# A change to a kernel

A Trainium2 kernel in Tile. Each change is traced through the code before it is run; then its result is given, and at the end why.

## The inputs

From the reference program:

~~~python
D_MODEL = 1024
BATCH = 1
SEQ = 256
DEPTH = 2
HEAD_DIM = 64
A_HEADS = 4
DILATED_PATTERNS = ((128, 1), (512, 4), (2048, 16))
WIN_BLOCK = 64
B_HEADS = 8
MLA_Q_LORA = 384
MLA_KV_LORA = 256
MLA_NOPE = 64
MLA_ROPE = 32
MLA_V = 64
ROPE_THETA = 10000.0
C_HEADS = 4
DIFF_QK = 32
DIFF_V = 64
D_FF = 2816
QUERY_BLOCK = 128
EPS = 1e-6
NEG_INF = -1e30
A_COLS = 3 * A_HEADS * HEAD_DIM
B_COLS = MLA_Q_LORA + MLA_KV_LORA + MLA_ROPE
C_COLS = 2 * (C_HEADS * 2 * DIFF_QK) + C_HEADS * DIFF_V
N_IN = A_COLS + B_COLS + C_COLS
D_MIX = A_HEADS * HEAD_DIM + B_HEADS * MLA_V + C_HEADS * DIFF_V
DEPTH_2 = 1
M_HEADS = 4
M_HEAD_DIM = D_MODEL // (2 * M_HEADS)
M_CHUNK = 64
CONV_W = 4
A_HEADS_2 = 8
A_KV_GROUPS = 2
A_HPG = A_HEADS_2 // A_KV_GROUPS
A_HEAD_DIM = D_MODEL // (2 * A_HEADS_2)
CMP_BLOCK = 32
CMP_STRIDE = 16
SEL_BLOCK = 64
SEL_TOP_N = 16
WINDOW = 512
Q_BLOCK = 128
FORCED_BONUS = 1e3
NUM_BUCKETS = 32
MAX_DISTANCE = 128
N_EXPERTS = 32
TOP_K = 4
D_EXPERT = D_MODEL
def setup_inputs(seed=0):
    out = dict(first_inputs(seed))
    for name, value in second_inputs(seed + 1).items():
        if name != "x":
            out[name + "_2"] = value
    return out
def setup_inputs(seed=0):
    import zlib
    import numpy as np
    out = dict(_drawn_inputs(seed))
    spreads = {}
    factors = {'mla_q_norm': 3.483,
     'mla_kv_norm': 4.462,
     'g_post_ffn_2': 4.032,
     'pos_cmp_k_2': 8.0,
     'b_up_2': 8.0,
     'b_down_2': 8.0}
    for name, (base, spread) in spreads.items():
        noise = np.random.default_rng([zlib.crc32(name.encode()), seed]).standard_normal(out[name].shape)
        drawn = base * np.exp(spread * noise) if base else spread * noise
        out[name] = __import__('jax').numpy.asarray(drawn.astype(out[name].dtype))
    for name, factor in factors.items():
        out[name] = (out[name] * factor).astype(out[name].dtype)
    return out
~~~

## The kernel

This version passes the check below. Parts that the changes do not touch are left out, as marked.

~~~python
import math
from contextlib import ExitStack, contextmanager, nullcontext
import numpy as np
import concourse.bass as bass
import concourse.tile as tile
from concourse import mybir
F32 = mybir.dt.float32
F32R = mybir.dt.float32r
I32 = mybir.dt.int32
U32 = mybir.dt.uint32
BF16 = mybir.dt.bfloat16
AF = mybir.ActivationFunctionType
ALU = mybir.AluOpType
AX = mybir.AxisListType
PSUM = bass.MemoryType.PSUM
P = 128
S = 256
D = 1024
KD = D // P
# ... lines 20 to 28 left out
NE = 32
TOP_K = 4
CAP = 64
RING = 22
SLOTS = (2, 3, 13, 0, 1, 16, 15, 17, 4, 12, 14, 11, 5, 10, 6, 7, 18, 21, 19, 20, 8, 9)
WB = (8, 0, 2, 8)
TAKEN = 1000.0
# ... lines 36 to 55 left out
    tiles = [b[:, i * P:(i + 1) * P] for i in range(5)]
# ... lines 57 to 77 left out
def _mix2_pieces(w, w_out):
# ... lines 79 to 82 left out
    col = lambda m, i: m[:, i * P:(i + 1) * P]
    pair = lambda m, j: np.concatenate([m[:, 64 * j:64 * j + 64], m[:, 64 * (4 + j):64 * (4 + j) + 64]], 1)
    tiles = [kc, vc, ks, kw] + [pair(qa, j) for j in range(4)]
# ... lines 86 to 88 left out
        out.append(_pad(np.concatenate([_pad(nat[k], 320) for k in g], 1), UNIT))
# ... lines 90 to 92 left out
    out += [_t(col(om, i)) for i in range(4)]
    mix = [w_out[k * P:(k + 1) * P] for k in range(4)]
    mix += [np.concatenate([w_out[512 + 64 * h:576 + 64 * h] for h in (j, 4 + j)], 0) for j in range(4)]
    for k in WO2_ORDER:
        out.append(mix[k])
# ... lines 98 to 100 left out
def _consts2():
    p = np.arange(P)
    tri = (p[:, None] <= p[None, :]).astype(np.float32)
    causal = np.where(p[None, :] <= p[:, None], 0.0, -1e30).astype(np.float32)
    u = np.arange(GW)
    d = 255 - u
    n = np.maximum(d, 0)
    nf = np.maximum(n, 1).astype(np.float32)
    lg = np.log(nf / np.float32(16)) / np.float32(math.log(128 / 16)) * np.float32(16)
    big = np.minimum(16 + lg.astype(np.int32), 31)
    b = np.where(n < 16, n, big)
    oh = np.zeros((P, GW), np.float32)
    oh[b[d >= 0], u[d >= 0]] = 1.0
    oh[32, u[d < 0]] = 1.0
    return np.ascontiguousarray(np.concatenate([tri, causal, oh], 1))
GW = 528
# ... lines 117 to 131 stand in the diff
    key = iota.copy()
# ... lines 133 to 150 stand in the diff
    return np.concatenate([u, d], 1).reshape(NE * 12, P, CHUNK)
def _pack(pieces):
    w = np.concatenate(pieces, 1)
    n = w.shape[1]
    return [np.ascontiguousarray(w[:, i:min(i + CHUNK, n)]).reshape(-1) for i in range(0, n, CHUNK)]
FFN_COLS = (2 * KF * KD + KD * KF) * P
MIX_COLS = (14 * 8 + 8 * 4 + 8 * 3 + 4 * 2 + 2 * 4 + 8 * 8) * P
def _consts():
    t = np.arange(S)
    off = t[None, :] - t[:, None]
    c = (np.abs(off) <= 64).astype(np.float32)
    for d in (4, 16):
        c += ((off % d == 0) & (np.abs(off) <= 64 * d)).astype(np.float32)
    far = np.where(c > 0, 0.0, 1e34).astype(np.float32)
    lay = lambda m: m.reshape(2, P, S).transpose(1, 0, 2).reshape(P, 2 * S)
    p = np.arange(P)
    inv = (10000.0 ** (-(p % 16).astype(np.float64) / 16)).astype(np.float32)
    sgn = np.where(p % 32 < 16, -1.0, 1.0).astype(np.float32)
    halves = np.stack([(p < 64), (p >= 64)], 1).astype(np.float32)
    scale = np.stack([np.where(p < 64, -0.25, -1.0), np.where(p < 64, -4.0, -16.0) * 32.0 ** -0.5], 1)
    return np.concatenate([lay(c), lay(far), inv[:, None], sgn[:, None], halves, scale,
                           np.eye(P, dtype=np.float32)], 1).astype(np.float32)
C_MULT, C_FAR, C_INV, C_SGN, C_HALF, C_SCALE, C_N, C_ID = 0, 512, 1024, 1025, 1026, 1028, 1030, 1030
BIG = 3e38
def quads(t):
    return t.rearrange("p (a b) -> p a b", a=4)
class Weights:
    def __init__(self, nc, tc, ctx, flat, raw_bufs, unit_bufs, ahead):
# ... lines 179 to 181 left out
        self.rows = ctx.enter_context(tc.tile_pool(name="rrow", bufs=3))
# ... lines 183 to 193 left out
    def add(self, cols, extra=()):
        first = len(self.units)
# ... lines 196 to 215 left out
    def load(self, upto, between=lambda: None):
        while self.nd < min(upto, len(self.chunks)):
            src, off, w = self.chunks[self.nd]
            t = self.rp.tile([P, CHUNK], F32, tag="wraw", name="wraw")
            src = src[off:off + P * w].rearrange("(p c) -> p c", p=P)
            if self.nd == 0:
                for a, b in zip(FIRST, FIRST[1:]):
                    self.nc.sync.dma_start(t[:, a:b], src[:, a:b])
                    between()
            else:
                self.nc.sync.dma_start(t[:, :w], src)
            self.raw[self.nd] = t
            self.nd += 1
# ... lines 229 to 241 left out
    def get(self, first, col, width):
        u = first + col // UNIT
        self.split(u + 1 + self.ahead)
        for k in [k for k in self.hl if k < u - self.keep]:
            self.hl.pop(k)
        o = col % UNIT
        hi, lo = self.hl[u]
        return hi[:, o:o + width], lo[:, o:o + width]
class Kernel:
    def __init__(self, nc, tc, ctx, ins, outs):
        self.nc, self.tc, self.ctx, self.ins, self.outs = nc, tc, ctx, ins, outs
        self.const = ctx.enter_context(tc.tile_pool(name="const", bufs=1))
# ... lines 254 to 261 left out
    def sc(self):
        return self.psc.tile([P, 512], F32, tag="sc", name="sc")
    def pt(self):
        return self.ppt.tile([P, 512], F32, tag="pt", name="pt")
    def pv(self):
        return self.ppv.tile([P, 512], F32, tag="pv", name="pv")
# ... lines 268 to 288 left out
    def rows(self, ps, y, cols):
# ... lines 290 to 311 left out
        ps = self.pv()
# ... lines 313 to 324 left out
    def ffn(self, l, n, first, next_gain, ada=None, hooks={}, last=False):
        nc, W = self.nc, self.W
        with ExitStack() as ctx:
            hp = ctx.enter_context(self.tc.tile_pool(name=f"ffn{l}{n}", bufs=1, reuse_waits="tile"))
# ... lines 329 to 342 left out
            def gate(f):
# ... lines 344 to 404 left out
        ps = self.pt()
# ... lines 406 to 428 left out
    def in_place(self):
        last = {}
# ... lines 431 to 437 left out
    def ordered(self):
        traced = self.nc.cur_bb.bb.instructions
        last = traced[-1]
        yield
        traced = self.nc.cur_bb.bb.instructions
        before = {}
# ... lines 444 to 533 left out
    def mixer(self, l, first, next_gain):
# ... lines 535 to 538 left out
        mp = ctx.enter_context(self.tc.tile_pool(name=f"mix{l}", bufs=1, reuse_waits="tile"))
        pp = ctx.enter_context(self.tc.tile_pool(name=f"prob{l}", bufs=4, reuse_waits="tile"))
# ... lines 541 to 546 left out
        def proj(i, ps=None, ks=range(KD)):
# ... lines 548 to 579 left out
        def norm_c(y):
# ... lines 581 to 584 left out
            r2 = mp.tile([P, 2], F32, name="r2")
# ... lines 586 to 612 left out
        def proj_qk(i, name, scale, c=1.0):
# ... lines 614 to 768 left out
        ps = [proj(i, None, range(KD - 1)) for i in range(2)]
# ... lines 770 to 853 left out
    def tables2(self, tp):
        nc, v, g = self.nc, self.nc.vector, self.nc.gpsimd
        ins = self.ins
# ... lines 857 to 872 left out
        def row(h):
# ... lines 874 to 899 left out
        nc, v, ins = self.nc, self.nc.vector, self.ins
        self.btab_dram = self.tc.dram_tile([96, 3, D], BF16, name="btab_dram")
# ... lines 902 to 918 left out
    def mixer2(self, first):
# ... lines 920 to 922 left out
        pp = ctx.enter_context(self.tc.tile_pool(name="pr2", bufs=3, reuse_waits="tile"))
        mp = ctx.enter_context(self.tc.tile_pool(name="mx2", bufs=1, reuse_waits="tile"))
# ... lines 925 to 932 left out
        ins = self.ins
# ... lines 934 to 943 left out
        sg = mp.tile([P, 2, 24], F32, name="sg")
# ... lines 945 to 953 left out
        bias = [mp.tile([P, n, 416], F32, name=f"bias{n}") for n in (5, 3)]
# ... lines 955 to 973 left out
        ps = self.pv()
# ... lines 975 to 1036 left out
        def natural(off, n, stride, dst):
            ps = [self.acc(), self.acc()]
            for k in range(KD):
                w = W.get(first, off(k), n)
                for t in range(2):
                    xs = slice(t * P, (t + 1) * P)
# ... lines 1043 to 1117 left out
        def mscore(h):
# ... lines 1119 to 1123 left out
            for b, s in ((0, slice(0, P)), (1, slice(P, 3 * P))):
                v.scalar_tensor_tensor(e[:, s], ps[:, s], 128.0 ** -0.5, e[:, s], ALU.mult, ALU.mult,
                                       accum_out=den[:, b, h:h + 1])
# ... lines 1127 to 1133 left out
        def mout(h):
            pt = self.pt()
# ... lines 1136 to 1140 left out
            nc.tensor.matmul(ps[:, 0:S], vm[:, 0, h * P:(h + 1) * P], w[:, 0:S], start=True, stop=False,
                             skip_group_check=True)
            nc.tensor.matmul(ps[:, P:S], vm[:, 1, h * P:(h + 1) * P], w[:, S:3 * P], start=False, stop=True,
                             skip_group_check=True)
# ... lines 1145 to 1147 left out
        def ascore(h):
            g, j = h // 4, h % 4
            rows = slice(64 * g, 64 * g + 64)
# ... lines 1151 to 1179 left out
        def atrans(parts):
            c0, c1, s0, s1, w0, w1 = parts
            pt = self.pt()
            for i, b in enumerate((s0, s1[:, 0:P], w0, w1[:, 0:P])):
                nc.tensor.transpose(pt[:, i * P:(i + 1) * P], b, self.ident)
            a = pp.tile([P, 1024], F32, tag="at", name="at")
            nc.scalar.copy(a[:, 0:512], pt)
            pt = self.pv()
# ... lines 1188 to 1194 left out
        def aout(j, ta):
            ps = self.sc()
            for n in range(5):
                for g in range(2):
# ... lines 1199 to 1201 left out
                    lhs, rhs, o = ((vs[:, 0], a[:, 0:S], 0), (vw[:, 0], a[:, S:2 * S], 0),
                                   (vct[:, g], a[0:16, 768:1024], 0), (vs[:, 1], a[:, 512:640], P),
                                   (vw[:, 1], a[:, 640:768], P))[n]
                    nc.tensor.matmul(ps[64 * g:64 * g + 64, o:S], lhs, rhs, start=n == 0, stop=n == 4,
                                     skip_group_check=True)
            put(4 + j, ps[:, 0:S])
        def gain_rows():
            gcol = self.tiny.tile([P, KD], F32, tag="gcol", name="gcol", bufs=1)
            v.tensor_tensor(gcol, self.modc[:, 16:24], self.g2[:, 1], ALU.mult)
            steps = []
# ... lines 1212 to 1224 left out
        def to_natural():
            for t in range(2):
                for h in range(2):
                    xs = self.x[:, 4 * h:4 * h + 4, t * P:(t + 1) * P]
# ... lines 1229 to 1255 left out
        with self.in_place():
            steps = gain_rows()
# ... lines 1258 to 1266 left out
        pr = {0: ascore(0)}
        proj_qk(0)
        proj_qk(1)
        pr[4] = ascore(4)
# ... lines 1271 to 1274 left out
        pr[1] = ascore(1)
# ... lines 1276 to 1278 left out
        pr[5] = ascore(5)
# ... lines 1280 to 1291 left out
        pr[2] = ascore(2)
        aout(1, (t0, t1))
        wo_k(0)
        pr[6] = ascore(6)
# ... lines 1296 to 1298 left out
        pr[3] = ascore(3)
# ... lines 1300 to 1302 left out
        pr[7] = ascore(7)
# ... lines 1304 to 1317 left out
        def out_y(t, hs):
            for h in hs:
# ... lines 1320 to 1322 left out
                sq = nc.scalar.activation(self.sc(), wo[t, h], AF.Square, accum_out=ss[:, 2 * t, h:h + 1])
                v.tensor_tensor(yg[:, t, f], wo[t, h], gcol_row[:, f], ALU.mult)
            return sq
        def out_x(t, r):
            for h in range(2):
                xs = self.x[:, 4 * h:4 * h + 4, t * P:(t + 1) * P]
                v.scalar_tensor_tensor(xs, quads(yg[:, t, h * 512:h * 512 + 512]), r, xs, ALU.mult, ALU.add)
        def square_x(t):
            for h in range(2):
                xs = self.x[:, 4 * h:4 * h + 4, t * P:(t + 1) * P]
                sq = nc.scalar.activation(quads(self.sc()), xs, AF.Square, accum_out=ss[:, 1 + 2 * t, h:h + 1])
# ... lines 1334 to 1340 left out
        with self.tc.issue_after(sq.ins):
            square_x(0)
        out_x(1, r)
        self.r2 = [self.natural_rstd(ss[:, 1:2], "r20")]
        self.last_square = square_x(1)
        self.r2.append(self.natural_rstd(ss[:, 3:4], "r21"))
# ... lines 1347 to 1360 stand in the diff
        self.wr = pool.tile([P, KD, NE], F32, name="wr")
# ... lines 1362 to 1374 stand in the diff
        self.block = pool.tile([P, P], F32, tag="block", name="block")
        nc.scalar.dma_start(self.block, ins["consts3"][:, M_BLOCK:M_BLOCK + P])
    def router_consts(self, tmp):
        nc, v = self.nc, self.nc.vector
        v.scalar_tensor_tensor(self.acol2, self.modc[:, 32:40], 1.0, self.g2[:, 2], ALU.add, ALU.mult)
        tmp = tmp.rearrange("p a b -> p (a b)")
        t, s = tmp[:, 0:KD * NE], tmp[:, KD * NE:KD * NE + NE]
        wide = lambda c: c.unsqueeze(2).to_broadcast([P, KD, NE])
        v.tensor_tensor(t.rearrange("p (j e) -> p j e", j=KD), self.wr, wide(self.modc[:, 24:32]), ALU.mult)
        v.tensor_reduce(s, t.rearrange("p (j e) -> p e j", j=KD), AX.X, ALU.add)
        ps = self.pv()
        nc.tensor.matmul(ps[:, 0:NE], self.ones, s, start=True, stop=True)
        v.tensor_tensor(self.brc, ps[:, 0:NE], self.brc, ALU.add)
        v.tensor_tensor(self.wr, self.wr, wide(self.acol2), ALU.mult)
    def busy(self, n):
        ps = self.pt()
        for _ in range(n):
            m = self.nc.tensor.matmul(ps, self.ones_b[0:96], self.btab[:, 0, 0:512], start=True, stop=True)
            self.tc.keep_in_program_order(m)
    def moe_head(self, mp, first_group):
        nc, v, ins, tiny = self.nc, self.nc.vector, self.ins, self.tiny
        both = [mp.tile([P, 2, 2, NE], F32, name=f"both{i}") for i in range(2)]
# ... lines 1397 to 1403 stand in the diff
            xT = tp.tile([P, KD, S], F32, name="xT")
            lg = tp.tile([P, 2, NE], F32, name="lg")
            top = tp.tile([P, 2, 8], F32, name="top")
            idx = tp.tile([P, 2, 8], U32, name="idx")
            fx = tp.tile([P, 2, 8], F32, name="fx")
            hot = tp.tile([P, 2, 4, NE], F32, name="hot")
            M = tp.tile([P, 2, NE], BF16, name="M")
            lp = self.pv()
            for t in range(2):
                pair = [self.acc(), self.acc()]
                for j in range(KD):
                    nc.tensor.transpose(pair[j // 4][:, j % 4 * P:(j % 4 + 1) * P], self.x[:, j, t * P:(t + 1) * P], self.ident)
                with self.tc.issue_after(self.last_square) if t else nullcontext():
                    for h in range(2):
                        nc.scalar.copy(xT[:, 4 * h:4 * h + 4, t * P:(t + 1) * P], quads(pair[h]))
# ... lines 1419 to 1423 left out
                v.scalar_tensor_tensor(lg[:, t], lp[:, t * NE:(t + 1) * NE], self.r2[t], self.brc, ALU.mult, ALU.add)
# ... lines 1425 to 1440 left out
            for o in self.out[0] + self.out[1]:
                self.tc.keep_in_program_order(nc.tensor.matmul(o, zero, self.ones_b[0:1, 0:1].to_broadcast([1, 512]), start=True,
                                                               stop=True, skip_group_check=True))
            v.scalar_tensor_tensor(self.pos, M, TAKEN, ps[:, 0:2 * NE].rearrange("p (t e) -> p t e", t=2), ALU.mult,
# ... lines 1445 to 1447 left out
            junk = tp.tile([P, NE], F32, name="junk")
            col = tp.tile([P, 3], F32, name="col")
            v.scalar_tensor_tensor(krow, ps[:, 2 * NE:3 * NE], float(NE), self.key, ALU.mult, ALU.subtract)
            v.scalar_tensor_tensor(junk, krow, 1.0, self.bsel, ALU.mult, ALU.mult, accum_out=col[:, 0:1])
            v.scalar_tensor_tensor(junk, krow, col[:, 0:1], self.ones[:, 0:NE], ALU.is_gt, ALU.mult, accum_out=col[:, 1:2])
            v.tensor_scalar(self.ssel, self.rank, col[:, 1:2], None, ALU.is_equal)
            qs = self.pv()
            nc.tensor.matmul(qs[0:1, 0:NE], self.ecol[0:NE], self.ssel[0:NE], start=True, stop=True)
# ... lines 1456 to 1468 stand in the diff
            nm = tp.tile([P, 2], F32, name="nm")
            sm = tp.tile([P, 2], F32, name="smx")
            v.tensor_scalar(nm, top[:, :, 0], -1.0, None, ALU.mult)
            for t in range(2):
                nc.scalar.activation(g4[:, t], top[:, t, 0:4], AF.Exp, bias=nm[:, t:t + 1], accum_out=sm[:, t:t + 1])
            nc.scalar.activation(nm, nm, AF.Sigmoid)
            v.reciprocal(sm, sm)
            for t in range(2):
                v.tensor_scalar(g4[:, t], g4[:, t], sm[:, t:t + 1], None, ALU.mult)
                v.tensor_tensor(hot[:, t], hot[:, t], g4[:, t].unsqueeze(2).to_broadcast([P, 4, NE]), ALU.mult)
                v.tensor_reduce(self.gate[:, t], hot[:, t].rearrange("p k e -> p e k"), AX.X, ALU.add)
            flat = [b.rearrange("p a t e -> p (a t e)") for b in both]
            mv = tp.tile([P, P], F32, name="mv")
            v.tensor_tensor(mv.rearrange("p (k e) -> p k e", k=4), self.block.rearrange("p (k e) -> p k e", k=4),
                            self.ssel.unsqueeze(1).to_broadcast([P, 4, NE]), ALU.mult)
            qs = self.pv()
            nc.tensor.transpose(qs[:, 0:P], flat[0], self.ident)
            bt = tp.tile([P, P], F32, name="bt")
            nc.scalar.copy(bt, qs[:, 0:P])
            nc.tensor.matmul(qs[:, P:2 * P], bt, mv, start=True, stop=True)
# ... lines 1489 to 1501 stand in the diff
            for t in range(2):
                nc.tensor.matmul(ps[:, i * w:(i + 1) * w], self.x[:, j + i, t * P:(t + 1) * P], pr[:, t],
# ... lines 1504 to 1585 stand in the diff
        return sel
    def overflow(self, ring, finish):
# ... lines 1588 to 1609 stand in the diff
            at = sp_.tile([P, 1], F32, name="at")
            v.memset(at, 0.0)
            with tc.For_i(0, NE) as e:
                hot = ep.tile([P, NE], F32, tag="hot", name="hot")
                junk = ep.tile([P, NE], F32, tag="junk", name="junk")
                pos = ep.tile([P, 2, 1], F32, tag="opos", name="opos")
                gate = ep.tile([P, 2, 1], F32, tag="ogate", name="ogate")
                bsel = ep.tile([96, 1], F32, tag="obsel", name="obsel")
                v.tensor_scalar(hot, self.iota, at, None, ALU.is_equal)
                for t in range(2):
                    for a, b in ((positions, pos), (self.gate, gate)):
# ... lines 1621 to 1627 stand in the diff
                            raw[c] = ring[c].tile([P, CHUNK], F32, tag="ring", name="oring")
# ... lines 1629 to 1638 stand in the diff
                v.tensor_scalar(at, at, 1.0, None, ALU.add)
    def moe(self):
        nc, v, tc, ins = self.nc, self.nc.vector, self.tc, self.ins
        ctx = ExitStack()
        ring = [ctx.enter_context(tc.tile_pool(name=f"ring{i}", bufs=1, reuse_waits="tile", side="right"))
                for i in range(RING)]
        ring = [ring[i] for i in SLOTS]
        mp = ctx.enter_context(tc.tile_pool(name="moe", bufs=1, reuse_waits="tile"))
# ... lines 1647 to 1650 left out
        for u in range(NU + 1):
# ... lines 1652 to 1654 left out
            for x, c in parts:
                if 0 <= x < NU:
                    uses += [(UNITS[x][0], c + i) for i in range(4)]
        seq = list(dict.fromkeys(uses))
        place = {n: i for i, n in enumerate(seq)}
        spare = [ring[(len(seq) + i) % RING] for i in range(2)]
        def load(upto):
            while nd[0] < min(upto, len(seq)):
                e, c = n = seq[nd[0]]
                t = ring[nd[0] % RING].tile([P, CHUNK], F32, tag="ring", name="ring")
                row = c * P
                cols = [slice(0, CHUNK)]
                if nd[0] == len(seq) - 1:
                    cols = [slice(0, D), slice(D, CHUNK)]
                if e >= len(FIXED):
                    if which[e] is None:
                        which[e] = nc.values_load(self.order[0:1, e:e + 1], engines=(mybir.EngineType.SP,), min_val=0,
                                                  max_val=NE - 1)
                    row = which[e] * (12 * P) + row
                    for f in cols:
                        nc.sync.dma_start(t[:, f], src[bass.ds(row, P), f])
                else:
                    row += FIXED[e] * 12 * P
                    tc.keep_in_program_order(nc.sync.dma_start(t, src[row:row + P]))
                raw[n] = t
                nd[0] += 1
        def chunks(u):
            e = UNITS[u][0]
            def chunk(c):
                load(place[e, c] + (RING if u + 1 == NU or UNITS[u + 1][0] != e else 1))
                return raw[e, c]
            return chunk
# ... lines 1687 to 1700 stand in the diff
        self.moe_head(mp, first_group)
# ... lines 1702 to 1709 stand in the diff
            v.tensor_tensor(col, self.modc[:, 40:48], self.g2[:, 3], ALU.mult)
            t = spare[0].tile([P, CHUNK], F32, tag="ring", name="post")
            self.post_row, r = t[:, 0:D], t[:, D:2 * D].rearrange("p (a b) -> p a b", a=KD)
            v.tensor_tensor(r, self.ones.unsqueeze(1).to_broadcast([P, KD, P]), col.unsqueeze(2).to_broadcast([P, KD, P]),
                            ALU.mult)
            def half(h):
                ps = self.pt()
                for i in range(4):
                    nc.tensor.transpose(ps[:, i * P:(i + 1) * P], r[:, 4 * h + i], self.ident)
                nc.scalar.copy(self.post_row[:, h * 512:h * 512 + 512], ps)
            return [lambda h=h: half(h) for h in range(2)]
        def turn(o):
            o["a"] = self.expert_turn(o["a"], ep)
# ... lines 1723 to 1730 stand in the diff
            n["sp"], n["gs"] = spreads.pop(u)
            n["sel"] = sel = self.select(self.ssel[0:96, e:e + 1], ep)
# ... lines 1733 to 1740 stand in the diff
                    between[1][2] = [lambda: self.expert_out(ys, old["sp"], [0])]
                    between[1][4] = [lambda: self.expert_out(ys, old["sp"], [1])]
            for f, (a, k) in zip(steps, ((0, 1), (0, 5), (1, 1), (1, 5), (1, 6))[-len(steps):]):
                between[a].setdefault(k, []).append(f)
            with self.pe_in_order():
                gl = self.expert_gate(self.expert_up(0, xg, sel, chunk, between[0]), ep, "gl", "yl")
            if u and not last:
                ys = down(old)
            with self.pe_in_order():
                n["a"] = self.expert_act(self.expert_up(1, xg, sel, chunk, between[1]), gl, ep, "yh" if last else "aT")
            if last:
                ys = down(old)
                turn(n)
                self.expert_out(ys, old["sp"])
            old = n
        self.expert_out(down(old), old["sp"])
        work.close()
        def finish():
            res = spare[1].tile([P, CHUNK], F32, tag="ring", name="res").rearrange("p (t d) -> p t d", t=2)
            s4 = self.tiny.tile([P, 4, 2], F32, tag="ss", name="s4", bufs=1)[:, 0:2]
            half = lambda h: slice(h * 512, h * 512 + 512)
# ... lines 1762 to 1776 left out
    def build(self):
        nc, ins = self.nc, self.ins
# ... lines 1779 to 1783 left out
        self.ident = self.const.tile([P, P], F32, name="ident")
        nc.scalar.dma_start(self.ident, ins["consts"][:, C_ID:C_ID + P])
        self.modc = self.const.tile([P, 48], F32, name="modc")
        self.ones = self.const.tile([P, P], F32, name="ones")
        v.memset(self.ones, 1.0)
        nc.scalar.activation(self.tiny.tile([P, 1], F32, tag="first", name="first", bufs=1), self.ones[:, 0:1], AF.Square)
# ... lines 1790 to 1818 left out
        for i, s in enumerate(order):
            last = i + 1 == len(order)
# ... lines 1821 to 1847 left out
        self.moe_consts(self.ctx.enter_context(self.tc.tile_pool(name="moec", bufs=1, side="right")))
# ... lines 1849 to 1851 left out
    def constants(self):
        nc, v, ins = self.nc, self.nc.vector, self.ins
# ... lines 1854 to 1866 left out
        self.mult = self.cst[:, C_MULT:C_MULT + 2 * S].rearrange("p (t s) -> p t s", t=2)
# ... lines 1868 to 1875 left out
        for l in range(2):
            lam_init = 0.8 - 0.6 * math.exp(-0.3 * l)
            v.tensor_scalar(gh[:, l:l + 1], small[:, l, 5:6], 1.0 - lam_init, None, ALU.mult)
            for i in range(2):
                v.scalar_tensor_tensor(lt, lamv[:, l, 2 * i], 1.0, lamv[:, l, 2 * i + 1], ALU.mult, ALU.mult,
                                       accum_out=lam[:, l, i:i + 1])
# ... lines 1882 to 1886 left out
def layout(i):
# ... lines 1888 to 1892 left out
        np.concatenate([t.reshape(2, KD, P) for t in g] + [i["final_norm"].reshape(1, KD, P)], 0).transpose(2, 0, 1))
# ... lines 1894 to 1913 left out
    pos = np.stack([i["pos_cmp_k_2"][0], i["pos_cmp_v_2"][0]])
# ... lines 1915 to 1930 left out
    arrays, ins = {}, {}
    for name, a in layout({k: np.asarray(v) for k, v in inputs.items()}).items():
        arrays[f"in_{name}_dram"] = a
        ins[name] = nc.dram_tensor(f"in_{name}_dram", list(a.shape), mybir.dt.from_np(a.dtype), kind="ExternalInput").ap()
# ... lines 1935 to 1939 left out
~~~

## The check

Each version is built for the chip and then run in the instruction-level simulator with its race detector on. The run must end, and the outputs must be finite and agree with the reference within bounds. A version can fail by a data race, a semaphore race, a deadlock, NaN or inf, wrong values, a read of memory that it has not written, or a refusal by the build. The simulator fills memory that was never written with NaN and refuses most reads of bytes that still belong to an earlier tile. Tile gives a tile its slot at its first write; tiles of one tag take their slots in the order in which the code first writes them, while other ready work may be reordered; a deadlock over slots is found when the kernel is built.

## Change 1, to the kernel above

~~~diff
--- before.py
+++ after.py
@@ -117,15 +117,21 @@
 K_TRI, K_CAUSAL, K_OH, K_N = 0, 128, 256, 256 + GW
 HEADS = (7, 3, 6, 2, 5, 1, 4, 0)
 FIXED = (0, 11, 22)
-DOUBLE = (15, 9, 23, 5)
-STEPS = list(range(len(FIXED))) + list(DOUBLE)
-STEPS += [s for s in range(NE) if s not in STEPS]
+KINDS = "FFFM" + 4 * "MLDLMLL"
+STEPS = [s for kind in "FDML" for s in range(NE) if KINDS[s] == kind]
 RANK = [STEPS.index(s) for s in range(NE)]
-UNITS = [(s, r) for s in range(NE) for r in range(1 + (s in DOUBLE))]
+UNITS = [(s, o, n) for s in range(NE)
+         for o, n in {"D": ((0, CAP), (CAP, CAP)), "L": ((0, CAP // 2),)}.get(KINDS[s], ((0, CAP),))]
 NU = len(UNITS)
+GROUPS = []
+for _u, _n in enumerate(n for _, _, n in UNITS):
+    if GROUPS and sum(n for _, _, n in UNITS[GROUPS[-1][0]:_u]) + _n <= P:
+        GROUPS[-1] = (GROUPS[-1][0], _u + 1)
+    else:
+        GROUPS.append((_u, _u + 1))
 def _consts3():
     p = np.arange(P)
-    slots = np.broadcast_to(TAKEN + np.arange(4 * CAP, dtype=np.float32), (P, 4 * CAP))
+    slots = np.broadcast_to(TAKEN + np.arange(2 * CAP, dtype=np.float32), (P, 2 * CAP))
     iota = np.broadcast_to(np.arange(NE, dtype=np.float32), (P, NE))
     sel = (p[:, None] % NE == np.arange(NE)[None, :]).astype(np.float32)
     stri = (p[:, None] < p[None, :]).astype(np.float32)
@@ -133,18 +139,18 @@
     key[:, FIXED] = -3e5, -2e5, -1e5
     rank = np.broadcast_to(np.array(RANK, np.float32), (P, NE))
     block = (p[:, None] // NE == p[None, :] // NE).astype(np.float32)
-    single = np.broadcast_to(np.array([s not in DOUBLE for s in range(NE)], np.float32), (P, NE))
+    room = np.broadcast_to(np.array([sum(n for x, _, n in UNITS if x == s) for s in range(NE)], np.float32), (P, NE))
     return np.ascontiguousarray(np.concatenate([slots, iota, sel, stri, rank, block, (p % NE).astype(np.float32)[:, None], key,
-                                                single], 1))
+                                                room], 1))
 M_SLOTS = 0
-M_IOTA = M_SLOTS + 4 * CAP
+M_IOTA = M_SLOTS + 2 * CAP
 M_SEL = M_IOTA + NE
 M_STRI = M_SEL + NE
 M_RANK = M_STRI + P
 M_BLOCK = M_RANK + NE
 M_COL = M_BLOCK + P
 M_KEY = M_COL + 1
-M_SINGLE = M_KEY + NE
+M_ROOM = M_KEY + NE
 def _expert_chunks(up, down):
     u = up.reshape(NE, 4, 2, P, 2, D).transpose(0, 4, 1, 3, 2, 5).reshape(NE, 8, P, CHUNK)
     d = down.reshape(NE, 2, 4, P, D).transpose(0, 2, 3, 1, 4).reshape(NE, 4, P, CHUNK)
@@ -1347,14 +1353,14 @@
         ctx.close()
     def moe_consts(self, pool):
         nc, v, ins = self.nc, self.nc.vector, self.ins
-        self.slots = pool.tile([P, 4 * CAP], F32, name="slots")
+        self.slots = pool.tile([P, 2 * CAP], F32, name="slots")
         self.iota = pool.tile([P, NE], F32, name="iota")
         self.btab = pool.tile([96, 3, D], BF16, name="btab")
         self.bsel = pool.tile([P, NE], F32, name="bsel")
         self.rank = pool.tile([P, NE], F32, name="rank")
         self.ecol = pool.tile([P, 1], F32, name="ecol")
         self.key = pool.tile([P, NE], F32, name="key")
-        self.single = pool.tile([P, NE], F32, name="single")
+        self.room = pool.tile([P, NE], F32, name="room")
         self.stri = pool.tile([P, P], BF16, name="stri")
         self.ones_b = pool.tile([P, P], BF16, name="ones_b")
         stri = pool.tile([P, P], F32, tag="block", name="stri32")
@@ -1362,13 +1368,13 @@
         self.brc = pool.tile([P, NE], F32, name="brc")
         self.acol2 = pool.tile([P, KD], F32, name="acol2")
         for dst, src in ((self.wr, ins["w_router"]), (self.brc, ins["b_router"].partition_broadcast(P)),
-                         (self.slots, ins["consts3"][:, M_SLOTS:M_SLOTS + 4 * CAP]),
+                         (self.slots, ins["consts3"][:, M_SLOTS:M_SLOTS + 2 * CAP]),
                          (self.iota, ins["consts3"][:, M_IOTA:M_IOTA + NE]),
                          (stri, ins["consts3"][:, M_STRI:M_STRI + P]),
                          (self.bsel, ins["consts3"][:, M_SEL:M_SEL + NE]),
                          (self.rank, ins["consts3"][:, M_RANK:M_RANK + NE]),
                          (self.ecol, ins["consts3"][:, M_COL:M_COL + 1]), (self.key, ins["consts3"][:, M_KEY:M_KEY + NE]),
-                         (self.single, ins["consts3"][:, M_SINGLE:M_SINGLE + NE]), (self.btab, self.btab_dram)):
+                         (self.room, ins["consts3"][:, M_ROOM:M_ROOM + NE]), (self.btab, self.btab_dram)):
             nc.scalar.dma_start(dst, src)
         v.memset(self.ones_b, 1.0)
         v.tensor_copy(self.stri, stri)
@@ -1397,7 +1403,7 @@
         self.pos, self.gate = both[0][:, 0], both[0][:, 1]
         self.spos, self.sgate = both[1][:, 0], both[1][:, 1]
         self.ssel = mp.tile([P, NE], F32, name="ssel")
-        self.over = mp.tile([1, 3], I32, name="over")
+        self.over = mp.tile([1, 2], I32, name="over")
         self.order = mp.tile([1, NE], I32, name="order")
         with ExitStack() as ctx:
             tp = ctx.enter_context(self.tc.tile_pool(name="route", bufs=1, reuse_waits="tile"))
@@ -1456,13 +1462,12 @@
             v.tensor_copy(self.order, qs[0:1, 0:NE])
             v.scalar_tensor_tensor(junk, ps[:, 2 * NE:3 * NE], 1.0, self.bsel, ALU.mult, ALU.mult, accum_out=col[:, 2:3])
             nc.tensor.matmul(qs[0:1, NE:2 * NE], col[0:NE, 2:3], self.ssel[0:NE], start=True, stop=True)
-            cnt = tp.tile([1, NE + 3], F32, name="cnt")
-            v.scalar_tensor_tensor(cnt[:, 3:], qs[0:1, NE:2 * NE], float(CAP), self.single[0:1], ALU.is_gt, ALU.mult)
-            v.tensor_reduce(cnt[:, 1:2], cnt[:, 3:], AX.X, ALU.max)
-            v.tensor_reduce(cnt[:, 2:3], qs[0:1, NE:2 * NE], AX.X, ALU.max)
-            v.tensor_scalar(cnt[:, 2:3], cnt[:, 2:3], 2.0 * CAP, None, ALU.is_gt)
-            v.tensor_reduce(cnt[:, 0:1], cnt[:, 1:3], AX.X, ALU.max)
-            v.tensor_copy(self.over, cnt[:, 0:3])
+            cnt = tp.tile([1, NE + 2], F32, name="cnt")
+            v.tensor_tensor(cnt[:, 2:], qs[0:1, NE:2 * NE], self.room[0:1], ALU.is_gt)
+            v.tensor_reduce(cnt[:, 0:1], cnt[:, 2:], AX.X, ALU.max)
+            v.tensor_reduce(cnt[:, 1:2], qs[0:1, NE:2 * NE], AX.X, ALU.max)
+            v.tensor_scalar(cnt[:, 1:2], cnt[:, 1:2], 2.0 * CAP, None, ALU.is_gt)
+            v.tensor_copy(self.over, cnt[:, 0:2])
             for _ in first_group:
                 pass
             g4 = tp.tile([P, 2, 4], F32, name="g4")
@@ -1489,13 +1494,15 @@
             v.tensor_copy(flat[1], qs[:, P:2 * P])
     def pick(self, of):
         v = self.nc.vector
-        pr = self.gp.tile([P, 2, len(of) * CAP], F32, tag="pr", name="pr", bufs=2)
+        pr = self.gp.tile([P, 2, P], F32, tag="pr", name="pr", bufs=2)[:, :, 0:sum(n for _, _, n in of)]
         for t in range(2):
-            for i, (pos, r) in enumerate(of):
-                v.tensor_scalar(pr[:, t, i * CAP:(i + 1) * CAP], self.slots[:, r * CAP:(r + 1) * CAP], pos[:, t:t + 1],
-                                self.r2[t], ALU.is_equal, ALU.mult)
+            at = 0
+            for pos, o, n in of:
+                v.tensor_scalar(pr[:, t, at:at + n], self.slots[:, o:o + n], pos[:, t:t + 1], self.r2[t], ALU.is_equal,
+                                ALU.mult)
+                at += n
         return pr
-    def gather(self, xs, j, pr, ps):
+    def gather(self, x, j, pr, ps):
         nc = self.nc
         w = pr.shape[2]
         for i in range(2):
@@ -1504,82 +1511,88 @@
                                  start=t == 0 and i == 0, stop=t == 1, skip_group_check=True)
         for i in range(2):
             a, b = self.acol2[:, j + i:j + i + 1], self.modc[:, 24 + j + i:25 + j + i]
-            for n, x in enumerate(xs):
-                o = ps[:, i * w + n * CAP:i * w + n * CAP + CAP]
-                if j % 4 == 0 or j == 6 and len(xs) == 1:
-                    nc.scalar.activation(x[:, j + i], o, AF.Identity, bias=b, scale=a)
-                else:
-                    nc.vector.tensor_scalar(x[:, j + i], o, a, b, ALU.mult, ALU.add)
-    def spread(self, pos, r, gate, pool, bufs):
+            o = ps[:, i * w:(i + 1) * w]
+            if j % 4 == 0:
+                nc.scalar.activation(x[:, j + i], o, AF.Identity, bias=b, scale=a)
+            else:
+                nc.vector.tensor_scalar(x[:, j + i], o, a, b, ALU.mult, ALU.add)
+    def spread(self, pos, o, n, gate, pool, bufs):
         nc, v = self.nc, self.nc.vector
-        pf = self.gp.tile([P, 2, 2, CAP], F32, tag="pf", name="pf")
-        slots = self.slots[:, r * CAP:(r + 1) * CAP].unsqueeze(1).to_broadcast([P, 2, CAP])
+        pf = self.gp.tile([P, 2, P], F32, tag="pf", name="pf")
+        slots = self.slots[:, o:o + n].unsqueeze(1).to_broadcast([P, P // n, n])
         ps = self.pv()
         for t in range(2):
-            v.tensor_scalar(pf[:, t], slots, pos[:, t:t + 1], None, ALU.is_equal)
-            nc.tensor.transpose(ps[:, t * P:(t + 1) * P], pf[:, t].rearrange("p a b -> p (a b)"), self.ident)
+            v.tensor_scalar(pf[:, t].rearrange("p (a b) -> p a b", b=n), slots, pos[:, t:t + 1], None, ALU.is_equal)
+            nc.tensor.transpose(ps[:, t * P:(t + 1) * P], pf[:, t], self.ident)
         for t in range(2):
-            nc.tensor.matmul(ps[:, S:S + 1], pf[:, t].rearrange("p a b -> p (a b)"), gate[:, t:t + 1], start=t == 0,
-                             stop=t == 1, skip_group_check=True)
+            nc.tensor.matmul(ps[:, S:S + 1], pf[:, t], gate[:, t:t + 1], start=t == 0, stop=t == 1, skip_group_check=True)
         sp = pool.tile([P, S], F32R, tag="sp", name="sp", bufs=bufs)
         gs = pool.tile([P, 1], F32, tag="gs", name="gs", bufs=bufs)
         nc.scalar.copy(sp, ps[:, 0:S])
         nc.vector.tensor_copy(gs, ps[:, S:S + 1])
         return sp, gs
     def products(self, ps, lhs, rhs, first, last):
-        for h in range(2):
-            m = self.nc.tensor.matmul(ps[64 * h:64 * h + 64], lhs, rhs[:, h * 512:h * 512 + 512], start=first, stop=last,
+        n = lhs.shape[1]
+        w = D * n // P
+        for h in range(P // n):
+            m = self.nc.tensor.matmul(ps[n * h:n * h + n, 0:w], lhs, rhs[:, h * w:h * w + w], start=first, stop=last,
                                       skip_group_check=True)
         return m
     def expert_up(self, part, xg, sel, chunk, between={}):
-        ps = self.sc()
+        n = xg.shape[2]
+        ps = self.sc()[:, 0:D * n // P]
         for k in range(KD):
             self.products(ps, xg[:, k], chunk(4 * part + k // 2)[:, k % 2 * D:k % 2 * D + D], k == 0, False)
             for f in between.get(k, ()):
                 f()
-        self.last_up = self.products(ps, sel, self.btab[:, part], False, True).ins
+        self.last_up = self.products(ps, sel[:, 0:n], self.btab[:, part], False, True).ins
         return ps
     def expert_gate(self, ps, pool, gl, sg):
         v = self.nc.vector
-        gl = pool.tile([P, 512], F32, tag=gl, name="gl")
-        sg = pool.tile([P, 512], F32, tag=sg, name="sg")
+        gl, sg = [pool.tile([P, 512], F32, tag=t, name=t)[:, 0:ps.shape[1]] for t in (gl, sg)]
         v.tensor_scalar(gl, ps, LIMIT, None, ALU.min)
         self.nc.scalar.activation(sg, gl, AF.Sigmoid, scale=ALPHA)
         v.tensor_tensor(gl, gl, sg, ALU.mult)
         return gl
     def expert_act(self, ps, gl, pool, ln="aT"):
         v = self.nc.vector
-        ln = pool.tile([P, 512], F32, tag=ln, name="ln")
+        ln = pool.tile([P, 512], F32, tag=ln, name="ln")[:, 0:ps.shape[1]]
         v.tensor_scalar(ln, ps, LIMIT, -LIMIT, ALU.min, ALU.max)
         v.scalar_tensor_tensor(gl, ln, 1.0, gl, ALU.add, ALU.mult)
         return gl
     def expert_turn(self, a, pool):
+        w = a.shape[1]
         pt = self.pt()
-        for c in range(4):
+        for c in range(w // P):
             self.nc.tensor.transpose(pt[:, c * P:(c + 1) * P], a[:, c * P:(c + 1) * P], self.ident)
         aT = pool.tile([P, 512], F32, tag="aT", name="aT")
-        self.nc.scalar.copy(aT, pt)
-        return quads(aT)
+        self.nc.scalar.copy(aT[:, 0:w], pt[:, 0:w])
+        n = w // P
+        m = P * w // D
+        return [aT[:, k % n * P + k // n * m:k % n * P + k // n * m + m] for k in range(KD)]
     def expert_down(self, aT, sel, gs, chunk, pool, yh, yl):
         nc, v = self.nc, self.nc.vector
-        ps = self.sc()
-        self.products(ps, sel, self.btab[:, 2], True, False)
+        n = aT[0].shape[1]
+        w = D * n // P
+        ps = self.sc()[:, 0:w]
+        self.products(ps, sel[:, 0:n], self.btab[:, 2], True, False)
         for c in range(4):
             for h in range(2):
-                self.products(ps, aT[:, c, 64 * h:64 * h + 64], chunk(8 + c)[:, h * D:h * D + D],
-                              False, c == 3 and h == 1)
-        yh = pool.tile([P, 512], F32R, tag=yh, name="yh")
-        yl = pool.tile([P, 512], F32R, tag=yl, name="yl")
+                self.products(ps, aT[4 * h + c], chunk(8 + c)[:, h * D:h * D + D], False, c == 3 and h == 1)
+        yh, yl = [pool.tile([P, 512], F32R, tag=t, name=t)[:, 0:w] for t in (yh, yl)]
         nc.scalar.activation(yh, ps, AF.Copy, scale=gs)
         v.scalar_tensor_tensor(yl, ps, gs, yh, ALU.mult, ALU.subtract)
         return yh, yl
     def expert_out(self, ys, sp, ts=(0, 1)):
+        w = ys[0].shape[1]
+        n = D // w
         for t in ts:
             for q in range(2):
-                for h in range(2):
-                    rows = slice(64 * h, 64 * h + 64)
-                    self.nc.tensor.matmul(self.out[t][h], sp[rows, t * P:(t + 1) * P], ys[q][rows], start=False, stop=q == 1,
-                                          skip_group_check=True)
+                for h in [b * (n // 2) + a for a in range(n // 2) for b in range(2)]:
+                    rows = slice(P // n * h, P // n * (h + 1))
+                    o = h * w
+                    self.nc.tensor.matmul(self.out[t][o // 512][:, o % 512:o % 512 + w], sp[rows, t * P:(t + 1) * P],
+                                          ys[q][rows], start=False, stop=q == 1, skip_group_check=True)
     def select(self, bsel, pool):
         sel = pool.tile([96, CAP], BF16, tag="bsl", name="bsl", bufs=2)
         self.nc.vector.tensor_scalar(sel, self.ones[0:96, 0:CAP], bsel, None, ALU.mult)
@@ -1588,22 +1601,26 @@
         nc, v, tc = self.nc, self.nc.vector, self.tc
         load = lambda i: nc.values_load(self.over[0:1, i:i + 1], min_val=0, max_val=1)
         with tc.If(load(0) > 0):
+            with tc.tile_pool(name="ovp", bufs=1) as pp:
+                col = pp.tile([P, 1], F32, name="ocol")
+                junk = pp.tile([P, NE], F32, name="ojunk")
+                row = pp.tile([P, P], F32, name="orow")
+                pos = pp.tile([P, 2, NE], F32, name="oposs")
+                left = pp.tile([P, 2, NE], F32, name="oleft")
+                v.scalar_tensor_tensor(junk, self.ssel, 1.0, self.room, ALU.mult, ALU.mult, accum_out=col)
+                v.tensor_scalar(row, self.ones, col, TAKEN, ALU.mult, ALU.add)
+                ps = self.pt()
+                nc.tensor.transpose(ps[:, 0:P], row, self.ident)
+                v.tensor_tensor(left, self.pos, ps[:, 0:NE].unsqueeze(1).to_broadcast([P, 2, NE]), ALU.is_ge)
+                v.tensor_tensor(pos, self.pos, left, ALU.mult)
+                self.more_slots(ring, pos)
             with tc.If(load(1) > 0):
                 with tc.tile_pool(name="ovp", bufs=1) as pp:
-                    col = pp.tile([P, 1], F32, name="ocol")
-                    junk = pp.tile([P, NE], F32, name="ojunk")
-                    row = pp.tile([P, P], F32, name="orow")
                     pos = pp.tile([P, 2, NE], F32, name="oposs")
-                    v.scalar_tensor_tensor(junk, self.ssel, 1.0, self.single, ALU.mult, ALU.mult, accum_out=col)
-                    v.tensor_scalar(row, self.ones, col, None, ALU.mult)
-                    ps = self.pt()
-                    nc.tensor.transpose(ps[:, 0:P], row, self.ident)
-                    v.tensor_tensor(pos, self.pos, ps[:, 0:NE].unsqueeze(1).to_broadcast([P, 2, NE]), ALU.mult)
-                    self.more_slots(ring, pos, (1,))
-            with tc.If(load(2) > 0):
-                self.more_slots(ring, self.pos, (2, 3))
+                    v.tensor_scalar(pos, self.pos, 2.0 * CAP, None, ALU.subtract)
+                    self.more_slots(ring, pos)
             finish()
-    def more_slots(self, ring, positions, rs):
+    def more_slots(self, ring, positions):
         nc, v, tc = self.nc, self.nc.vector, self.tc
         src = self.ins["experts"].rearrange("n p c -> (n p) c")
         with tc.tile_pool(name="ovs", bufs=1) as sp_, tc.tile_pool(name="ovf", bufs=1) as ep:
@@ -1621,7 +1638,7 @@
                         v.scalar_tensor_tensor(junk, a[:, t], 1.0, hot, ALU.mult, ALU.mult, accum_out=b[:, t])
                 v.scalar_tensor_tensor(junk[0:96], self.bsel[0:96], 1.0, hot[0:96], ALU.mult, ALU.mult, accum_out=bsel)
                 sel = self.select(bsel, ep)
-                for r in rs:
+                for r in range(2):
                     raw = {}
                     def chunk(c):
                         if c not in raw:
@@ -1629,10 +1646,10 @@
                             nc.sync.dma_start(raw[c], src[bass.ds((e * 12 + c) * P, P)])
                         return raw[c]
                     xg = ep.tile([P, KD, CAP], F32, tag="yh", name="oxg")
-                    pr = self.pick([(pos[:, :, 0], r)])
+                    pr = self.pick([(pos[:, :, 0], r * CAP, CAP)])
                     for j in range(0, KD, 2):
-                        self.gather([xg], j, pr, self.pt())
-                    sp, gs = self.spread(pos[:, :, 0], r, gate[:, :, 0], ep, 1)
+                        self.gather(xg, j, pr, self.pt())
+                    sp, gs = self.spread(pos[:, :, 0], r * CAP, CAP, gate[:, :, 0], ep, 1)
                     gl = self.expert_gate(self.expert_up(0, xg, sel, chunk), ep, "gl", "yl")
                     a = self.expert_turn(self.expert_act(self.expert_up(1, xg, sel, chunk), gl, ep), ep)
                     self.expert_out(self.expert_down(a, sel, gs, chunk, ep, "yh", "yl"), sp)
@@ -1687,14 +1704,17 @@
         load(RING)
         gp = self.gp = ctx.enter_context(tc.tile_pool(name="grp", bufs=1, reuse_waits="tile"))
         groups, spreads = {}, {}
-        def group(u, pos):
-            of = UNITS[u:u + 2]
-            pr = self.pick([(pos(e), r) for e, r in of])
-            xs = [gp.tile([P, KD, CAP], F32, tag="xg", name="xg", bufs=3) for _ in of]
-            groups.update({u + i: x for i, x in enumerate(xs)})
-            return [lambda j=j, ps=(self.pt, self.pv)[j // 2 % 2]: self.gather(xs, j, pr, ps()) for j in range(0, KD, 2)]
+        def group(first, pos):
+            of = UNITS[slice(*first)]
+            pr = self.pick([(pos(e), o, n) for e, o, n in of])
+            x = gp.tile([P, KD, P], F32, tag="xg", name="xg", bufs=2)[:, :, 0:pr.shape[2]]
+            at = 0
+            for i, (_, _, n) in enumerate(of):
+                groups[first[0] + i] = x[:, :, at:at + n]
+                at += n
+            return [lambda j=j, ps=(self.pt, self.pv)[j // 2 % 2]: self.gather(x, j, pr, ps()) for j in range(0, KD, 2)]
         def first_group():
-            for f, ps in zip(group(0, lambda e: self.pos[:, :, FIXED[e]]), (self.sc, self.sc, self.pt, self.pv)):
+            for f, ps in zip(group(GROUPS[0], lambda e: self.pos[:, :, FIXED[e]]), (self.sc, self.sc, self.pt, self.pv)):
                 f(ps=ps)
                 yield
         first_group = first_group()
@@ -1702,8 +1722,8 @@
         work = ExitStack()
         ep = work.enter_context(tc.tile_pool(name="exp", bufs=1, reuse_waits="tile"))
         def slots(u, pos=self.spos, gate=self.sgate):
-            e, r = UNITS[u]
-            spreads[u] = self.spread(pos[:, :, e], r, gate[:, :, e], gp, 2)
+            e, o, n = UNITS[u]
+            spreads[u] = self.spread(pos[:, :, e], o, n, gate[:, :, e], gp, 2)
         slots(0, self.pos, self.gate)
         def post():
             col = self.tiny.tile([P, KD], F32, tag="gcol", name="gcol2", bufs=1)
@@ -1723,8 +1743,9 @@
         def down(o):
             with self.pe_in_order():
                 return self.expert_down(o["a"], o["sel"], o["gs"], o["chunk"], ep, "yh", "yl")
+        starts = {first: (first, end) for first, end in GROUPS}
         old = None
-        for u, (e, r) in enumerate(UNITS):
+        for u, (e, _, _) in enumerate(UNITS):
             n = {}
             n["chunk"] = chunk = chunks(u)
             xg = groups.pop(u)
@@ -1733,8 +1754,8 @@
             last = u == NU - 1
             between = [{}, {}]
             steps = post() if last else [lambda: slots(u + 1)]
-            if u % 2 and not last:
-                steps = group(u + 1, lambda e: self.spos[:, :, e]) + steps
+            if u + 1 in starts:
+                steps = group(starts[u + 1], lambda e: self.spos[:, :, e]) + steps
             if u:
                 between[0][3] = [lambda: turn(old)]
                 if not last:
~~~

### Trace

1. Hunks in order.
- Constants: `KINDS`, `STEPS`, `UNITS` as (step, offset, n), `GROUPS`; `slots` 128 wide; `single` becomes `room`.
- `moe_consts`, `moe_head`: `over` [1,2], `cnt` [1,34], compare against `room`.
- `pick`, `gather`: `pr` [P,2,P] sliced, one `x`, one evacuation per `i`.
- `spread`: `pf` [P,2,P], slots repeated P//n times.
- `products`, `expert_up/gate/act/turn/down/out`: width w = D·n/P, P//n partition blocks; tiles in `sc`, `pt`, `self.out`.
- `overflow`, `more_slots`: masked positions, two rounds each.
- `group`, `slots`, main loop: tag `xg` [P,8,128] with bufs=2, `starts`.

2. Constants. `KINDS` has 4+28 = 32 letters: F 3, D 4, M 9, L 16. D steps are 6, 13, 20, 27. NU = 3+8+9+16 = 36; sizes are 64,64,64,64, then four times 64,32,64,64,32,64,32,32. Groups: (0,2), (2,4), then (4,6)=96, (6,8)=128, (8,10)=96, (10,12)=64, repeating to (34,36). Check at u=10: 96+32 = 128 ≤ P, so u10 joins, and the line above is wrong. Corrected: (8,11)=128; u11 (32) opens a group, u12 (64) joins, u13 (32) joins: (11,14)=128; (14,16)=128; (16,19); (19,22); (22,24); (24,27); (27,30); (30,32); (32,35); (35,36)=32. `RANK` gives FIXED steps 0..2, D ranks 3..6, M 7..15, L 16..31, so the lightest experts get 32 slots.

3. Steps list. The zip target has five entries; group gives 4 plus `slots` 1 = 5. At u=35, 36 is not in `starts`, and `post()` gives 2. `groups.pop(u)` finds u because the first group is built by `first_group` and each later one at unit start−1.

4. Tag `xg`, bufs=2. Group g+1 is first written during the last unit of group g, whose slot is live; it takes the slot of g−1, whose readers (`expert_up` of earlier units) were traced earlier. Two slots suffice. Size goes from 3×2 KiB to 2×4 KiB, +2 KiB; `slots` loses 512 B. The total cannot be formed. Only `[0:pr.shape[2]]` is written and read; `pr` likewise.

5. `gather`: 2w ≤ 256 columns in one bank, `start` only on t=0,i=0. The i=1 columns have bits cleared by that start and are overwritten, then accumulated. ScalarE and VectorE choose by j, so one tile has one reader engine. The removed `j == 6` branch carried no wait.

6. `products`, n=32: w=256, h=0..3, output partitions 0, 32, 64, 96, columns 0:256. Each `start=True` at k=0 clears bits only in the quadrants it writes, per the Trainium skill, PSUM — Partial Sum Buffer, so the four groups are independent. These are column tiles with K=128 (96 for `sel`), which may share a bank. Whether the builder accepts output start 96 is not printed; TensorE: Matmul & The Clock Gate in the Trainium skill lists 0/32/64/96 as positions. Gate and act tiles are sliced to `ps.shape[1]` = 256, all 128 partitions written.

7. Layout of `aT`. For n=32, `a[32h+s, c]` holds feature 256h+c. Two transposes: `pt[p, c·128+32h+s]` = feature 256h+128c+p. Feature tile k = 2h+c; the code takes `k % 2 * P + k // 2 * 32` with m = 128·256/1024 = 32. This matches. For n=64: k%4·128 + k//4·64, the old `aT[:, c, 64h:]` for k = 4h+c. Down weights: `reshape(NE, 2, 4, P, D).transpose(0, 2, 3, 1, 4)` puts row tile 4h+c in chunk 8+c half h, and `aT[4 * h + c]` pairs with it. The copy reads `pt[:, 0:w]` only, all written.

8. `spread`, n=32: `pf` repeats the slots four times, so `sp` and `gs` row 32h+s belong to slot s, as in `yh`. Tokens with position ≥ o+n match nothing and are left to overflow.

9. `expert_out`, w=256: local n=4, order `b*2+a` for a, then b: h = 0, 2, 1, 3. Rows 0:32→`out[t][0][:,0:256]`, 64:96→`out[t][1][:,0:256]`, 32:64→`out[t][0][:,256:512]`, 96:128→`out[t][1][:,256:512]`. The operands start at partitions 0, 64, 32, 96 with K=32: four different row tiles. Do two row tiles write one bank? h=0 (row tile 0) and h=1 (row tile 32) both write `out[t][0]`, a 512-column fp32 tile, one bank, all 128 partitions. h=2 and h=3 share `out[t][1]`. In the earlier code w=512 gave rows 0:64 bank 0 and rows 64:128 bank 1, never crossing inside the call. Now the two writers are separated only by one matmul on yet another row tile. Matmuls on distinct row groups run concurrently, starting about 4 ns apart; program order of start and end does not prevent overlap. The PSUM page quoted in step 6 states that different row tiles cannot access one bank at the same time, disjoint columns included, and that software must synchronise them. Both are TensorE instructions on the same tile, on disjoint columns, so they get queue order only, and the loop holds no wait. The q=1 pass repeats it: h=0 follows q=0's h=1 in bank 0 with only h=3 between. First occurrence: u=5 (step 5, L), whose `expert_out` runs in unit 6 at `between[1][2]`, on every input. This is an unordered bank conflict.

10. Operand legality there: float32r at row start 96 with K=32, N=256. The skill lists that row position; it does not say that float32r is refused in a 32-row tile. A build refusal stays possible but unshown.

11. Overflow flags. `cnt[:, 2:]` compares step-ordered counts with `room`; one PSUM input. `cnt[:, 0:2]` are both written before the copy. Count > 128 implies count > room, so nesting is sound. In the branch, `col` is room of each expert, `row` = room+1000, transposed to columns; `left` masks positions ≥ 1000+room, and rounds cover 0..127, so room..127 is handled once. The second call subtracts 128: positions 128..255 map to 1000..1127; lower and untaken ones fall below 1000. `left` and `pos` are written before `more_slots`. With 1024 assignments and 16 experts capped at 32, the branch may run; it uses n=64 only. `finish()` placement is unchanged.

12. Weighing. Indices, layouts, slots and written-bits close. The one fault shown by printed lines is step 9: row tiles 0/32 and 64/96 write shared banks with nothing but queue order, on every run, ahead of any overflow. The alternating h order suggests an attempt to space them, and a detector looking only at adjacent matmuls might accept it, so a pass is possible. A refusal for position 96 or space would come earlier but rests on unseen behaviour. Expected first failure: PSUM bank conflict.

Verdict before the run: it fails with a data race (chance of passing: 36 in 100).

### Result

The version failed with a data race.

~~~text
PsumBankConflict: PSUM bank conflict (core 0): PE WRITE(acc_14826) and the earlier PE WRITE(acc_14826) both use PSUM bank 2, partitions 0-31, and nothing orders them: the earlier instruction is PE instruction #9713 and engine PE is only synchronized with PE instructions through #9706. PSUM collision: two Tensor Engine matmuls from different row tiles (stationary operands at SBUF partitions 0 and 32, tiling mode 32x128) write the same PSUM bank quadrant (partitions 0-127 and 0-127) without ordering. The PE array runs different row tiles of one tiling mode concurrently; on trn2 this is NRT error 1004 (PSUM_COLLISION) at 4 or more fp32 columns per matmul and silently wrong sums at 1-2 columns.
Prior Instruction I-15904 :  PE Matmult wait:S[Activation_49]>=1040 out=[dt.float32@acc_14826_set:[[512, 128], [1, 256]]] in=[dt.float32r@yh_15893_set:[[512, 32], [1, 256]], dt.float32r@sp_15586_set:[[256, 32], [1, 128]]] start_tensor_calc=False stop_tensor_calc=False tile_size=(32, 128) tile_position=(0, 0) 
Current Instruction I-15906 :  PE Matmult out=[dt.float32@acc_14826_set+256:[[512, 128], [1, 256]]] in=[dt.float32r@yh_15893_set+16384:[[512, 32], [1, 256]], dt.float32r@sp_15586_set+8192:[[256, 32], [1, 128]]] start_tensor_calc=False stop_tensor_calc=False tile_size=(32, 128) tile_position=(32, 0) 
~~~

## Trying a fix

Step 9 found this. Prior I-15904 reads rows 0-31 (`sp` +0) and writes `acc_14826` columns 0:256. Current I-15906 reads rows 32-63 (`sp` +8192, position (32, 0)) and writes the same bank at +256, with PE synchronized only through #9706.

~~~diff
--- before.py
+++ after.py
@@ -1362,4 +1362,8 @@
         self.key = pool.tile([P, NE], F32, name="key")
         self.room = pool.tile([P, NE], F32, name="room")
+        self.parity = pool.tile([P, 2], F32, name="parity")
+        v.memset(self.parity, 0.0)
+        for h in range(4):
+            v.memset(self.parity[32 * h:32 * h + 32, h % 2:h % 2 + 1], 1.0)
         self.stri = pool.tile([P, P], BF16, name="stri")
         self.ones_b = pool.tile([P, P], BF16, name="ones_b")
@@ -1528,7 +1532,10 @@
             nc.tensor.matmul(ps[:, S:S + 1], pf[:, t], gate[:, t:t + 1], start=t == 0, stop=t == 1, skip_group_check=True)
         sp = pool.tile([P, S], F32R, tag="sp", name="sp", bufs=bufs)
-        gs = pool.tile([P, 1], F32, tag="gs", name="gs", bufs=bufs)
+        gs = pool.tile([P, 2], F32, tag="gs", name="gs", bufs=bufs)
         nc.scalar.copy(sp, ps[:, 0:S])
-        nc.vector.tensor_copy(gs, ps[:, S:S + 1])
+        if n == CAP:
+            v.tensor_copy(gs[:, 0:1], ps[:, S:S + 1])
+        else:
+            v.tensor_tensor(gs, self.parity, ps[:, S:S + 1].to_broadcast([P, 2]), ALU.mult)
         return sp, gs
     def products(self, ps, lhs, rhs, first, last):
@@ -1580,18 +1587,17 @@
             for h in range(2):
                 self.products(ps, aT[4 * h + c], chunk(8 + c)[:, h * D:h * D + D], False, c == 3 and h == 1)
-        yh, yl = [pool.tile([P, 512], F32R, tag=t, name=t)[:, 0:w] for t in (yh, yl)]
-        nc.scalar.activation(yh, ps, AF.Copy, scale=gs)
-        v.scalar_tensor_tensor(yl, ps, gs, yh, ALU.mult, ALU.subtract)
+        yh, yl = [pool.tile([P, 512], F32R, tag=t, name=t) for t in (yh, yl)]
+        for b in range(512 // w):
+            f, s = slice(b * w, b * w + w), gs[:, b:b + 1]
+            nc.scalar.activation(yh[:, f], ps, AF.Copy, scale=s)
+            v.scalar_tensor_tensor(yl[:, f], ps, s, yh[:, f], ALU.mult, ALU.subtract)
         return yh, yl
     def expert_out(self, ys, sp, ts=(0, 1)):
-        w = ys[0].shape[1]
-        n = D // w
         for t in ts:
             for q in range(2):
-                for h in [b * (n // 2) + a for a in range(n // 2) for b in range(2)]:
-                    rows = slice(P // n * h, P // n * (h + 1))
-                    o = h * w
-                    self.nc.tensor.matmul(self.out[t][o // 512][:, o % 512:o % 512 + w], sp[rows, t * P:(t + 1) * P],
-                                          ys[q][rows], start=False, stop=q == 1, skip_group_check=True)
+                for h in range(2):
+                    rows = slice(64 * h, 64 * h + 64)
+                    self.nc.tensor.matmul(self.out[t][h], sp[rows, t * P:(t + 1) * P], ys[q][rows], start=False, stop=q == 1,
+                                          skip_group_check=True)
     def select(self, bsel, pool):
         sel = pool.tile([96, CAP], BF16, tag="bsl", name="bsl", bufs=2)
~~~

Every output bank is again written by one 64-row tile: rows 0:64 to half 0, rows 64:128 to half 1. For 32 slots the parity weights zero the wrong 256 columns, so each sum stays the same. The `yh` and `yl` tiles already had 512 columns; only `parity` and a second `gs` column are added, after `slots` shrank by 512 bytes. Later groups and the overflow branch have not yet run, so a hidden second fault is the main risk. Chance of passing: 80 in 100.

The patched version passed the check.

The run confirms that the patched version passes, on the simulator only and not on a chip. The patch cures the fault: in `expert_out` rows 0:64 alone write `self.out[t][0]`, rows 64:128 alone `self.out[t][1]`, and no wait is added. It gives up the 256-column evacuation in `expert_down` and the 256-column output matmuls for 32-slot units. No run shown tells whether the overflow branch ran.

## Why change 1 failed

The rule is in the Trainium skill, PSUM — Partial Sum Buffer: matmuls from different row tiles of one tiling mode may not write one bank quadrant unordered, disjoint columns included. At 256 columns a chip would raise error 1004 (not run).

In the earlier kernel `slice(64 * h, 64 * h + 64)` went to `self.out[t][h]`, so this loop gave each bank one row tile.

The trace in hindsight. Step 9 decided it. Its first occurrence, u=5, is likely; the message names no unit.

Step 2's "(8,10)=96, (10,12)=64, repeating to (34,36)" was false. The step corrected itself to (8,11)=128 through (35,36)=32, which recounts as 15 groups.

Settled: the build accepted output start 96 (step 6), float32r in a 32-row tile (step 10) and the space (step 4), which the patched version's additions also fit. Step 12 left open whether the detector would accept the alternating order; it did not. Step 11's claim about untaken positions rested on partly left-out lines that write `self.pos`. The trace named no second fault, and the patched version showed none.

To carry over. When a change narrows the contraction rows of matmuls that write shared PSUM tiles, list each matmul's operand start partition against its output bank. With nothing that orders them, two row tiles of one tiling mode in one bank quadrant can collide even on disjoint columns with another matmul issued between them.
